# A change to a kernel

A Trainium2 kernel in Tile for eight cores. Each change is traced through the code before it is run; then its result is given, and at the end why.

## The reference

~~~python
import math
import jax, jax.numpy as jnp
from jax import lax
import numpy as np
D_MODEL = 1024
BATCH = 1
SEQ = 512
DEPTH = 1
ATTN_HEAD_DIM = 64
ATTN_Q_HEADS = 16
ATTN_KV_HEADS = 2
ATTN_GROUP = ATTN_Q_HEADS // ATTN_KV_HEADS
ATTN_WIDTH = ATTN_Q_HEADS * ATTN_HEAD_DIM
ATTN_KV_WIDTH = ATTN_KV_HEADS * ATTN_HEAD_DIM
WINDOW = 128
ATTN_BLOCK = 128
HGRN_EXPAND = 128
HGRN_HEADS = D_MODEL // HGRN_EXPAND
HGRN_K = HGRN_EXPAND
HGRN_V = D_MODEL // HGRN_HEADS
HGRN_KEY_WIDTH = HGRN_HEADS * HGRN_K
HGRN_WIDTH = HGRN_HEADS * HGRN_V
CHUNK = 64
FFN_HIDDEN = -(-(8 * D_MODEL) // (3 * 256)) * 256
EPS = 1e-6
NEG_INF = -1e30
IN_SPLITS = (ATTN_WIDTH, ATTN_KV_WIDTH, ATTN_KV_WIDTH,
             HGRN_KEY_WIDTH, HGRN_KEY_WIDTH, HGRN_WIDTH, HGRN_WIDTH,
             D_MODEL, D_MODEL)
IN_WIDTH = sum(IN_SPLITS)
kernel_name = "hybrid_swa_sink_hgrn2_gated_block"
def rmsnorm(x, g):
    xf = x.astype(jnp.float32)
    y = xf * lax.rsqrt(jnp.mean(xf * xf, axis=-1, keepdims=True) + EPS)
    return (y * g.astype(jnp.float32)).astype(x.dtype)
def split_columns(p):
    idx = np.cumsum(np.array(IN_SPLITS))[:-1].tolist()
    return jnp.split(p, idx, axis=-1)
def sliding_window_sink_attention(q, k, v, sinks):
    B, S = q.shape[0], q.shape[1]
    nb = S // ATTN_BLOCK
    qb = q.reshape(B, nb, ATTN_BLOCK, ATTN_KV_HEADS, ATTN_GROUP, ATTN_HEAD_DIM)
    kb = k.reshape(B, nb, ATTN_BLOCK, ATTN_KV_HEADS, ATTN_HEAD_DIM)
    vb = v.reshape(B, nb, ATTN_BLOCK, ATTN_KV_HEADS, ATTN_HEAD_DIM)
    def with_prev(t):
        prev = jnp.concatenate([jnp.zeros_like(t[:, :1]), t[:, :-1]], axis=1)
        return jnp.concatenate([prev, t], axis=2)
    kw, vw = with_prev(kb), with_prev(vb)
    scale = 1.0 / math.sqrt(ATTN_HEAD_DIM)
    scores = jnp.einsum('bnqhgd,bnkhd->bnhgqk', qb, kw).astype(jnp.float32) * scale
    qi = jnp.arange(ATTN_BLOCK)[:, None]
    kj = jnp.arange(2 * ATTN_BLOCK)[None, :]
    rel = qi + ATTN_BLOCK - kj
    key_pos = jnp.arange(nb)[:, None, None] * ATTN_BLOCK - ATTN_BLOCK + kj[None]
    valid = (rel >= 0)[None] & (rel < WINDOW)[None] & (key_pos >= 0)
    scores = jnp.where(valid[None, :, None, None], scores, NEG_INF)
    sink = jnp.broadcast_to(
        sinks.astype(jnp.float32).reshape(1, 1, ATTN_KV_HEADS, ATTN_GROUP, 1, 1),
        scores.shape[:-1] + (1,))
    probs = jax.nn.softmax(jnp.concatenate([scores, sink], axis=-1), axis=-1)[..., :-1]
    out = jnp.einsum('bnhgqk,bnkhd->bnqhgd', probs.astype(v.dtype), vw)
    return out.reshape(B, S, ATTN_WIDTH)
def hgrn2_chunkwise(q, k, v, log_f):
    B, S, H, K = q.shape
    V = v.shape[-1]
    n = S // CHUNK
    def to_chunks(t):
        return t.reshape(B, n, CHUNK, H, t.shape[-1]).transpose(1, 0, 3, 2, 4)
    causal = jnp.tril(jnp.ones((CHUNK, CHUNK), dtype=bool))
    def step(state, inp):
        qc, kc, vc, gc = inp
        b = jnp.cumsum(gc, axis=2)
        b_mid = b[:, :, CHUNK // 2 - 1:CHUNK // 2]
        b_last = b[:, :, -1:]
        a = jnp.einsum('bhck,bhsk->bhcs', qc * jnp.exp(b - b_mid), kc * jnp.exp(b_mid - b))
        a = jnp.where(causal, a, 0.0)
        o = (jnp.einsum('bhcs,bhsv->bhcv', a, vc)
             + jnp.einsum('bhck,bhkv->bhcv', qc * jnp.exp(b), state))
        state = (jnp.exp(b_last)[:, :, 0, :, None] * state
                 + jnp.einsum('bhsk,bhsv->bhkv', kc * jnp.exp(b_last - b), vc))
        return state, o
    s0 = jnp.zeros((B, H, K, V), jnp.float32)
    _, o = lax.scan(step, s0, (to_chunks(q), to_chunks(k), to_chunks(v), to_chunks(log_f)))
    return o.transpose(1, 0, 3, 2, 4).reshape(B, S, H, V)
def hgrn2_branch(hq, hf, hi, hg, lb, norm_g):
    B, S = hq.shape[0], hq.shape[1]
    fp = hf.astype(jnp.float32)
    log_f = jnp.log(lb + (1.0 - lb) * jax.nn.sigmoid(fp))
    k = (1.0 - lb) * jax.nn.sigmoid(-fp)
    q = jax.nn.silu(hq.astype(jnp.float32))
    shp_k = (B, S, HGRN_HEADS, HGRN_K)
    o = hgrn2_chunkwise(q.reshape(shp_k), k.reshape(shp_k),
                        hi.astype(jnp.float32).reshape(B, S, HGRN_HEADS, HGRN_V),
                        log_f.reshape(shp_k))
    o = o * lax.rsqrt(jnp.mean(o * o, axis=-1, keepdims=True) + EPS)
    o = o.reshape(B, S, HGRN_WIDTH) * norm_g.astype(jnp.float32)
    o = o * jax.nn.sigmoid(hg.astype(jnp.float32))
    return o.astype(hq.dtype)
def setup_float32(seed: int = 0) -> dict:
    key = jax.random.key(0)
    ks = jax.random.split(key, 20)
    D, F = D_MODEL, FFN_HIDDEN
    nrm = lambda k, shape, fan_in: jax.random.normal(k, shape, jnp.float32) * fan_in ** -0.5
    gain = lambda k, shape: 1.0 + 0.05 * jax.random.normal(k, shape, jnp.float32)
    return {
        "x": jax.random.normal(ks[0], (BATCH, SEQ, D), jnp.float32),
        "norm_mix_g": gain(ks[1], (DEPTH, D)),
        "w_in": nrm(ks[2], (DEPTH, D, IN_WIDTH), D),
        "b_in": 0.01 * jax.random.normal(ks[3], (DEPTH, IN_WIDTH), jnp.float32),
        "attn_sinks": 0.5 * jax.random.normal(ks[4], (DEPTH, ATTN_Q_HEADS), jnp.float32),
        "hgrn_lb_logits": gain(ks[5], (DEPTH + 1, HGRN_KEY_WIDTH)),
        "hgrn_norm_g": gain(ks[6], (DEPTH, HGRN_WIDTH)),
        "w_branch_attn": nrm(ks[7], (DEPTH, ATTN_WIDTH, D), ATTN_WIDTH),
        "w_branch_hgrn": nrm(ks[8], (DEPTH, HGRN_WIDTH, D), HGRN_WIDTH),
        "w_out": nrm(ks[9], (DEPTH, D, D), D),
        "norm_ffn_g": gain(ks[10], (DEPTH, D)),
        "w_ffn_gate": nrm(ks[11], (DEPTH, D, F), D),
        "w_ffn_up": nrm(ks[12], (DEPTH, D, F), D),
        "w_ffn_down": nrm(ks[13], (DEPTH, F, D), F),
        "norm_final_g": gain(ks[14], (D,)),
    }
def reference_float32(x, norm_mix_g, w_in, b_in, attn_sinks, hgrn_lb_logits, hgrn_norm_g,
              w_branch_attn, w_branch_hgrn, w_out, norm_ffn_g, w_ffn_gate, w_ffn_up,
              w_ffn_down, norm_final_g):
    lb_all = jnp.cumsum(jax.nn.softmax(hgrn_lb_logits.astype(jnp.float32), axis=0), axis=0)
    h = x
    for layer in range(DEPTH):
        u = rmsnorm(h, norm_mix_g[layer])
        p = jnp.einsum('bsd,de->bse', u, w_in[layer]) + b_in[layer]
        aq, ak, av, hq, hf, hi, hg, gate_a, gate_b = split_columns(p)
        y_attn = sliding_window_sink_attention(aq, ak, av, attn_sinks[layer])
        y_hgrn = hgrn2_branch(hq, hf, hi, hg, lb_all[layer], hgrn_norm_g[layer])
        ya = jnp.einsum('bse,ed->bsd', y_attn, w_branch_attn[layer])
        yb = jnp.einsum('bse,ed->bsd', y_hgrn, w_branch_hgrn[layer])
        merged = jax.nn.sigmoid(gate_a) * ya + jax.nn.sigmoid(gate_b) * yb
        h = h + jnp.einsum('bsd,de->bse', merged, w_out[layer])
        u = rmsnorm(h, norm_ffn_g[layer])
        z = (jax.nn.silu(jnp.einsum('bsd,df->bsf', u, w_ffn_gate[layer]))
             * jnp.einsum('bsd,df->bsf', u, w_ffn_up[layer]))
        h = h + jnp.einsum('bsf,fd->bsd', z, w_ffn_down[layer])
    return rmsnorm(h, norm_final_g)
_drawn_inputs = setup_float32
def setup_float32(seed=0):
    import zlib
    import numpy as np
    out = dict(_drawn_inputs(seed))
    spreads = {}
    factors = {'b_in': 5.456, 'attn_sinks': 8.0, 'hgrn_lb_logits': 8.0, 'hgrn_norm_g': 3.5}
    for name, (base, spread) in spreads.items():
        noise = np.random.default_rng([zlib.crc32(name.encode()), seed]).standard_normal(out[name].shape)
        drawn = base * np.exp(spread * noise) if base else spread * noise
        out[name] = __import__('jax').numpy.asarray(drawn.astype(out[name].dtype))
    for name, factor in factors.items():
        out[name] = (out[name] * factor).astype(out[name].dtype)
    return out
def setup_inputs():
    return {k: jnp.asarray(v).astype(jnp.bfloat16) for k, v in setup_float32(0).items()}
def reference(**inputs):
    out = reference_float32(**{k: v.astype(jnp.float32) for k, v in inputs.items()})
    return jax.tree.map(lambda v: v.astype(jnp.bfloat16), out)
~~~

## The kernel

This version passes the check below. Parts that the changes do not touch are left out, as marked.

~~~python
from concourse import mybir
import concourse.bass as bass
BF = mybir.dt.bfloat16
F32 = mybir.dt.float32
U8 = mybir.dt.uint8
ACTF = mybir.ActivationFunctionType
OP = mybir.AluOpType
AX = mybir.AxisListType
EPS = 1e-6
LNEXP = "natural_log_exp_and_others"
NEG = -1e30
def input_shard_spec():
# ... lines 13 to 22 left out
def kernel(tc, ins, outs):
    nc = tc.nc
    V, S, P, T = nc.vector, nc.scalar, nc.gpsimd, nc.tensor
    G = [list(range(8))]
    ET = mybir.EngineType
    with (
        tc.sbuf_pool(name="sb", bufs=1) as sb,
        tc.sbuf_pool(name="wk", bufs=2) as wk,
        tc.psum_pool(name="psA", bufs=6) as psA,
        tc.psum_pool(name="psB", bufs=2) as psB,
        tc.manual_schedule(engines={ET.Activation, ET.PE, ET.DVE, ET.Pool}),
    ):
        def mm_tile(name, shape=(128, 512)):
            return psA.tile(list(shape), F32, name=name, tag="mm")
        def tp_tile(name):
            return psB.tile([128, 1024], BF, name=name, tag="tp")
        pidg = nc.gpsimd.partition_id()
# ... lines 40 to 43 left out
        pid = nc.sync.partition_id()
        bin_ = ins["b_in"]
        kvo = pidg // 4 * 64
        ident = sb.tile([128, 128], BF, name="ident")
        P.memset(ident[:], 0.0)
        P.affine_select(out=ident[:], in_=ident[:], compare_op=OP.not_equal, fill=1.0, base=0,
# ... lines 50 to 52 left out
        rowF = sb.tile([1, 128], BF, name="rowF")
        S.preload_act_table_set(LNEXP)
        S.dma_start(out=rows1[:], in_=ins["norm_mix_g"][0].rearrange("(k p) -> k p", p=128))
        S.dma_start(out=rows[9:11, :], in_=ins["hgrn_lb_logits"][:, :])
        S.dma_start(out=rows[8:9, :], in_=ins["hgrn_norm_g"][:, :])
        b6 = bin_[0, 1280:7424].rearrange("(j c) -> j c", c=1024)
        P.dma_start(out=rows[0:6, :], in_=b6[:, bass.ds(pidg * 128, 128)])
        P.dma_start(out=rows[6:7, :], in_=bin_[:, bass.ds(pidg * 128, 128)])
        P.dma_start(out=rows[7:8, :].rearrange("p (a c) -> p a c", a=2),
                    in_=bin_[:, 1024:1280].rearrange("p (a c) -> p a c", a=2)[:, :, bass.ds(kvo, 64)])
        bv = sb.tile([128, 128], BF, name="bv")
        P.dma_start(out=bv[:], in_=bin_[:, bass.ds(pidg * 128 + 3328, 128)].to_broadcast([128, 128]))
        sinks = sb.tile([128, 2], BF, name="sinks")
        wi = ins["w_in"][0].rearrange("(k p) e -> p k e", p=128)
        def wslice(name, off):
            t = sb.tile([128, 8, 128], BF, name=name, tag=name)
            nc.sync.dma_start(out=t[:], in_=wi[:, :, bass.ds(pid * 128 + off, 128)])
            return t
        def colslice(name, src):
            t = sb.tile([128, 8, 128], BF, name=name)
            nc.sync.dma_start(out=t[:], in_=ins[src][0].rearrange("(k p) e -> p k e", p=128)[:, :, bass.ds(pid * 128, 128)])
# ... lines 74 to 76 left out
        nc.sync.dma_start(out=sinks[:], in_=ins["attn_sinks"][:, :].to_broadcast([128, 2]))
# ... lines 78 to 82 left out
        nc.sync.dma_start(out=rowF[:], in_=ins["norm_ffn_g"][:, :])
        w_gb = wslice("w_gb", 6400)
        w_ga = wslice("w_ga", 5376)
# ... lines 86 to 88 left out
        nc.sync.dma_start(out=xc[:], in_=ins["x"][0].rearrange("(t p) d -> p t d", p=128)[:, :, bass.ds(pid * 128, 128)])
        w_o = colslice("w_o", "w_out")
        w_g = sb.tile([128, 8, 352], BF, name="w_g")
        w_u = sb.tile([128, 8, 352], BF, name="w_u")
        w_d = sb.tile([128, 3, 1024], BF, name="w_d")
        gfin = sb.tile([128, 256], BF, name="gfin")
        nc.sync.dma_start(out=w_g[:], in_=ins["w_ffn_gate"][0].rearrange("(k p) e -> p k e", p=128))
        nc.sync.dma_start(out=w_u[:], in_=ins["w_ffn_up"][0].rearrange("(k p) e -> p k e", p=128))
        nc.sync.dma_start(out=gfin[:], in_=ins["norm_final_g"][:].rearrange("(j f) -> j f", j=4)
                          .unsqueeze(0).to_broadcast([32, 4, 256]))
        warm = sb.tile([128, 512], BF, name="warm")
        V.memset(warm[:], 0.0)
        eps = sb.tile([128, 1], F32, name="eps")
        V.memset(eps[:], EPS)
        wps = mm_tile("wps")
        for i in range(5):
            T.matmul(wps[:], lhsT=warm[:, 0:128], rhs=warm[:], start=True, stop=True)
        kz = sb.tile([128, 2, 512], BF, name="kz", tag="kz")
        V.memset(kz[:], 0.0)
        ones_m = sb.tile([128, 128], BF, name="ones_m")
# ... lines 109 to 115 stand in the diff
        P.memset(rmask[:, :, 0:1], 0.0)
        aT = sb.tile([128, 4, 128], BF, name="aT")
        P.memset(aT[:], 0.0)
        cm = sb.tile([128, 128], BF, name="cm")
        P.memset(cm[:], 1.0)
        P.affine_select(out=cm[:], in_=cm[:], compare_op=OP.is_ge, fill=0.0, base=0,
                        pattern=[[1, 128]], channel_multiplier=-1)
        P.memset(cm[0:64, 64:128], 0.0)
        cmu = sb.tile([128, 4, 128], U8, name="cmu")
        P.tensor_copy(cmu[:], cm[:].unsqueeze(1).to_broadcast([128, 4, 128]))
        amask = sb.tile([128, 2, 256], BF, name="amask")
        P.memset(amask[:], 0.0)
        P.affine_select(out=amask[:], in_=amask[:], compare_op=OP.is_ge, fill=NEG, base=-1,
                        pattern=[[0, 2], [1, 256]], channel_multiplier=-1)
        P.affine_select(out=amask[:], in_=amask[:], compare_op=OP.is_ge, fill=NEG, base=128,
                        pattern=[[0, 2], [-1, 256]], channel_multiplier=1)
        amask0 = sb.tile([128, 2, 160], BF, name="amask0")
# ... lines 133 to 143 left out
        vec1_ps = mm_tile("vec_ps")
        T.matmul(vec1_ps[:, 0:8], lhsT=rows1[:], rhs=ident[0:8, 0:8], start=True, stop=True)
        tpx = [(psB if q < 2 else psA).tile([128, 2, 512], BF, name="tpx", tag="tp" if q < 2 else "mm")
               for q in range(4)]
        def sq(eng, t):
            j = wk.tile([128, 1024], BF, name="j")
            if eng is S:
                S.activation(j[:], xt[t][:, 0:1024], ACTF.Square, accum_out=ssq[:, t:t + 1])
            else:
                V.scalar_tensor_tensor(j[:], xt[t][:, 0:1024], 1.0, xt[t][:, 0:1024], OP.mult, OP.mult,
                                       accum_out=ssq[:, t:t + 1])
        def xT(t):
            for k in KORD:
                T.transpose(tpx[k // 2][:, k % 2, 128 * t:128 * t + 128], xt[t][:, 128 * k:128 * k + 128], ident[:])
        def evac(k, eng):
            if eng is S:
                S.activation(uT[:, k, :], tpx[k // 2][:, k % 2, :], ACTF.Copy, scale=g1[:, k:k + 1])
            else:
                V.tensor_scalar(uT[:, k, :], tpx[k // 2][:, k % 2, :], g1[:, k:k + 1], None, OP.mult)
# ... lines 163 to 171 left out
        vec_ps = mm_tile("vec_ps")
        T.matmul(vec_ps[:, 0:11], lhsT=rows[:], rhs=ident[0:11, 0:11], start=True, stop=True)
# ... lines 174 to 177 left out
        S.activation(rst[:], ssq[:], ACTF.Ln, bias=eps[:], scale=1.0 / 1024)
        S.activation(rst[:], rst[:], ACTF.Exp, scale=-0.5)
        for t in range(4):
            V.tensor_scalar(dg[:, t, :], ident[:], rst[:, t:t + 1], None, OP.mult)
# ... lines 182 to 190 left out
        p_hf = mm_tile("p_hf")
        rb_ps = mm_tile("rb_ps")
        for i, k in enumerate(KHF):
            T.matmul(p_hf[:], lhsT=w_hf[:, k, :], rhs=uT[:, k, :], start=(i == 0), stop=(i == 7))
            if i == 4:
                for t in range(4):
                    T.matmul(rb_ps[:, 128 * t:128 * t + 128], lhsT=ones_m[:], rhs=dg[:, t, :], start=True, stop=True)
        S.activation(rb[:], rb_ps[:], ACTF.Copy)
        lbs = sb.tile([128, 2], F32, name="lbs")
        S.activation(rbb[:], rb_ps[:], ACTF.Copy)
        S.activation(dd[:], dd[:], ACTF.Exp, scale=-1.0)
        S.activation(dd[:], dd[:], ACTF.Ln, bias=1.0)
        S.activation(lbs[:], dd[:], ACTF.Exp, scale=-1.0)
# ... lines 204 to 206 left out
        nvec = sb.tile([128, 6], F32, name="nvec")
        V.tensor_scalar(nvec[:], vec[:, 0:6], -1.0, None, OP.mult)
        def sigmoid(out, e, src, neg_bias):
            S.activation(e, src, ACTF.Exp, bias=neg_bias, scale=-1.0)
            S.activation(e, e, ACTF.Ln, bias=1.0)
            S.activation(out, e, ACTF.Exp, scale=-1.0)
        uNt = [sb.tile([128, 1152], BF, name=f"un{q}", tag=f"x{q}") for q in range(4)]
        uN = [uNt[k // 2][:, 512 * (k % 2):512 * (k % 2) + 512] for k in range(8)]
        nomlb = sb.tile([128, 1], F32, name="nomlb")
        t_hf = sb.tile([128, 512], F32, name="t_hf", tag="b")
        V.tensor_tensor(t_hf[:], p_hf[:], rb[:], OP.mult)
        P.tensor_tensor(uN[6], uT[:, 6, :], rbb[:], OP.mult)
        P.tensor_tensor(uN[7], uT[:, 7, :], rbb[:], OP.mult)
        p_hq = mm_tile("p_hq")
        for k in range(8):
            T.matmul(p_hq[:], lhsT=w_hq[:, k, :], rhs=uT[:, k, :], start=(k == 0), stop=(k == 7))
        sig = sb.tile([128, 512], F32, name="sig", tag="sig")
        sigmoid(sig[:], t_hf[:], t_hf[:], nvec[:, 1:2])
        V.tensor_scalar(nomlb[:], omlb, -1.0, None, OP.mult)
        for k in range(4):
            V.tensor_tensor(uN[k], uT[:, k, :], rbb[:], OP.mult)
        logf = sb.tile([128, 512], F32, name="logf", tag="logf")
        S.activation(logf[:], sig[:], ACTF.Ln, bias=lb, scale=omlb)
        kk_ = sb.tile([128, 512], BF, name="kk", tag="kk")
        P.tensor_scalar(kk_[:], sig[:], nomlb[:], omlb, OP.mult, OP.add)
        t_hq = sb.tile([128, 512], F32, name="t_hq", tag="d")
        V.tensor_tensor(t_hq[:], p_hq[:], rb[:], OP.mult)
        sq_ = sb.tile([128, 512], F32, name="sq", tag="sq")
        sigmoid(sq_[:], sq_[:], t_hq[:], nvec[:, 0:1])
        V.tensor_tensor(uN[4], uT[:, 4, :], rbb[:], OP.mult)
        V.tensor_tensor(uN[5], uT[:, 5, :], rbb[:], OP.mult)
        def proj(name, w, ks=range(8), ps=None):
            if ps is None:
                ps = mm_tile(name)
            for k in ks:
                T.matmul(ps[:], lhsT=w(k), rhs=uN[k], start=(k == 0), stop=(k == 7))
            return ps
        p_vh = mm_tile("p_vh")
        for t in range(4):
            for k in range(8):
                T.matmul(p_vh[:, 128 * t:128 * t + 128], lhsT=uT[:, k, 128 * t:128 * t + 128], rhs=w_v[:, k, :],
                         start=(k == 0), stop=(k == 7))
        vh = sb.tile([128, 4, 128], BF, name="vh")
        def vh_cp(t):
            V.scalar_tensor_tensor(vh[:, t, :], p_vh[:, 128 * t:128 * t + 128], rst[:, t:t + 1], bv[:],
                                   OP.mult, OP.add)
        b = sb.tile([128, 512], F32, name="b", tag="b")
        V.tensor_tensor_scan(b[:], rmask[:].rearrange("p a c -> p (a c)"), logf[:], 0.0, OP.mult, OP.add)
        b3 = b[:].rearrange("p (c s) -> p c s", s=64)
        d = sb.tile([128, 8, 64], F32, name="dd_", tag="kz2")
        V.tensor_tensor(d[:], b3, b3[:, :, 31:32].to_broadcast([128, 8, 64]), OP.subtract)
        df = d[:].rearrange("p c s -> p (c s)")
        al = sb.tile([128, 7], F32, name="al")
        V.tensor_tensor(al[:].unsqueeze(2), d[:, 0:7, 63:64], b3[:, 1:8, 31:32], OP.add)
        E1 = sb.tile([128, 512], BF, name="E1", tag="E1")
        E2 = sb.tile([128, 512], BF, name="E2", tag="E2")
        S.activation(E2[:], df, ACTF.Exp, scale=-1.0)
        S.activation(E1[:], df, ACTF.Exp)
        S.activation(al[:], al[:], ACTF.Exp)
# ... lines 266 to 268 left out
        V.scalar_tensor_tensor(qs[:], t_hq[:], b_hq, sq_[:], OP.add, OP.mult)
        V.tensor_tensor(kt[:], kk_[:], E2[:], OP.mult)
        vh_cp(0)
        w_k = sb.tile([128, 8, 2, 64], BF, name="w_k", tag="w_k")
        P.tensor_copy(w_k[:, :, 0, :], w_kv[:, :, 0, bass.ds(kvg, 64)])
        P.tensor_copy(w_k[:, :, 1, :], w_kv[:, :, 1, bass.ds(kvg, 64)])
        for am in (amask, amask0):
            P.tensor_scalar(am[:, :, 0], sinks[:], 8.0, None, OP.mult)
        p_aq = proj("p_aq", lambda k: w_aq[:, k, :])
        wk_ = lambda k: w_k[:, k, :, :].rearrange("p a c -> p (a c)")
        w_hg_ = lambda k: w_hg[:, k, :]
        p_hg = proj("p_hg", w_hg_, range(3))
        kTt = sb.tile([128, 4, 128], BF, name="kTt")
        tp = tp_tile("tpk")
        for p in range(4):
            T.transpose(tp[:, 128 * p:128 * p + 128], kt[:, 128 * p:128 * p + 128], ident[:])
        V.tensor_copy(kTt[:].rearrange("p a c -> p (a c)"), tp[:, 0:512])
        for t in range(1, 4):
            vh_cp(t)
        V.tensor_tensor(qt[:], qs[:], E1[:], OP.mult)
        proj("p_hg", w_hg_, range(3, 8), p_hg)
        qa = sb.tile([128, 512], BF, name="qa")
        S.activation(qa[:], p_aq[:], ACTF.Identity, bias=b_aq)
# ... lines 292 to 301 stand in the diff
        yh = sb.tile([128, 512], BF, name="yh")
        t1 = sb.tile([128, 512], F32, name="t1", tag="sq")
        sga = sb.tile([128, 512], BF, name="sga")
        sgb = sb.tile([128, 512], BF, name="sgb")
        St = sb.tile([128, 7, 128], BF, name="St")
        Tc = sb.tile([128, 7, 128], F32, name="Tc")
        py, po, U, sc, pT, tpps = {}, {}, {}, {}, {}, {}
        def a_score(n):
            k0 = 32 if n == 0 else 1
            nk = 160 if n == 0 else 256
            pss = mm_tile("pss")
            s_ = pss[:, 0:2 * nk].rearrange("p (h k) -> p h k", h=2)
            am = amask0 if n == 0 else amask
            T.matmul(s_[:, :, 0:k0], lhsT=ident[:], rhs=am[:, :, 0:k0], start=True, stop=True)
            T.matmul(s_[:, :, k0:nk], lhsT=ident[:], rhs=am[:, :, k0:nk], start=True, stop=False)
            T.matmul(s_[:, :, k0:nk], lhsT=qa[:, 128 * n:128 * n + 128],
                     rhs=kz[:, :, 128 * (n + 1) - nk + k0:128 * (n + 1)], start=False, stop=True)
            sc[n] = s_
        def a_exp(n):
            nk = 160 if n == 0 else 256
            mx = wk.tile([128, 2], F32, name="mx", bufs=4)
            V.tensor_reduce(mx[:], sc[n], AX.X, OP.max)
            nm = wk.tile([128, 2], F32, name="nm", bufs=4)
            V.tensor_scalar(nm[:], mx[:], -0.125, None, OP.mult)
            for hd in range(2):
                S.activation(pp[n][:, hd, 256 - nk:256], sc[n][:, hd, :], ACTF.Exp, bias=nm[:, hd:hd + 1], scale=0.125)
        def a_tr(n, eng=None, copy=True):
            tpp = tpps[n] = tp_tile("tpp")
            for hd in range(2):
                for kb in range(2):
                    T.transpose(tpp[:, 256 * hd + 128 * kb:256 * hd + 128 * kb + 128],
                                pp[n][:, hd, 128 * kb:128 * kb + 128], ident[:])
            if copy:
                a_tc(n)
        def a_tc(n):
            pT[n] = wk.tile([128, 2, 2, 128], BF, name="pT", bufs=4)
            V.tensor_copy(pT[n][:].rearrange("p a b c -> p (a b c)"), tpps[n][:, 0:512])
        def a_pv(n):
            h, i0 = n // 2, 128 * (n % 2)
            if n % 2 == 0:
                py[h] = mm_tile("py")
            for c0, blocks in ((0, [(va[:, n, :], 1)] + ([(vp[:, n - 1, :], 0)] if n > 0 else [])),
                               (256, [(ones_m[:, 0:64], 1), (ones_m[:, 0:64], 0)])):
                for i, (w_, kb) in enumerate(blocks):
                    for hd in range(2):
                        T.matmul(py[h][64 * hd:64 * hd + 64, c0 + i0:c0 + i0 + 128], lhsT=w_, rhs=pT[n][:, hd, kb, :],
                                 start=(i == 0), stop=(i == len(blocks) - 1))
        def a_norm(h, f=None, *a):
            rl = wk.tile([128, 256], F32, name="rl")
            S.activation(rl[:], py[h][:, 256:512], ACTF.Ln)
            if f is not None:
                f(*a)
            S.activation(rl[:], rl[:], ACTF.Exp, scale=-1.0)
            V.tensor_tensor(ya_t[:, 256 * h:256 * h + 256], py[h][:, 0:256], rl[:], OP.mult)
        def v_t():
            S.activation(vT[:], p_k[64:128, :], ACTF.Identity, bias=b_k[64:128, :])
            tpv = tp_tile("tpv")
            for t in range(4):
                T.transpose(tpv[:, 64 * t:64 * t + 64], vT[:, 128 * t:128 * t + 128], ident[0:64, 0:64])
# ... lines 361 to 365 left out
        def u_mm():
            U[0], U[1] = mm_tile("U"), mm_tile("U")
            for p in range(4):
                for e in range(2):
                    T.matmul(U[e][:, 128 * p:128 * p + 128], lhsT=kTt[64 * e:64 * e + 64, p, :],
                             rhs=vh[64 * e:64 * e + 64, p, :], start=True, stop=True)
        def state(c):
# ... lines 373 to 375 left out
            else:
                V.scalar_tensor_tensor(Tc[:, c, :], Tc[:, c - 1, :], al[:, c - 1:c], uc, OP.mult, OP.add)
        def state_s(c):
            if c % 2:
                P.tensor_scalar(St[:, c, :], Tc[:, c, :], al[:, c:c + 1], None, OP.mult)
                return
            S.activation(St[:, c, :], Tc[:, c, :], ACTF.Copy, scale=al[:, c:c + 1])
        osq, lr = {}, {}
        def h_out(h):
            po[h] = mm_tile("po")
            for p in (2 * h, 2 * h + 1):
                o0 = 128 * (p % 2)
                T.matmul(po[h][:, o0:o0 + 128], lhsT=vh[:, p, :], rhs=aT[:, p, :], start=True, stop=False)
                for e in range(2):
# ... lines 390 to 392 left out
                    T.matmul(po[h][:, o0 + 64 * e:o0 + 64 * e + 64], lhsT=St[:, c - 1, :],
                             rhs=qt[:, 64 * c:64 * c + 64], start=False, stop=(e == 1))
            osq[h] = wk.tile([128, 256], BF, name="osq")
            S.activation(osq[h][:], po[h][:, 0:256], ACTF.Square)
        pms = {}
        def h_stat1m(h):
            pms[h] = psB.tile([128, 512], F32, name="pm", tag="tp")
            T.matmul(pms[h][:, 0:256], lhsT=oneD[:], rhs=osq[h][:], start=True, stop=True)
        def h_stat1a(h):
            lr[h] = wk.tile([128, 256], F32, name="lr")
            S.activation(lr[h][:], pms[h][:, 0:256], ACTF.Ln, bias=eps[:])
            S.activation(lr[h][:], lr[h][:], ACTF.Exp, scale=-0.5)
        def t1_(h):
            sl = slice(256 * h, 256 * h + 256)
            V.scalar_tensor_tensor(t1[:, sl], po[h][:, 0:256], vec[:, 8:9], lr[h][:], OP.mult, OP.mult)
        def yh_(h):
            sl = slice(256 * h, 256 * h + 256)
            P.tensor_tensor(yh[:, sl], t1[:, sl], sg[:, sl], OP.mult)
        Ya = [sb.tile([128, 8, 256], BF, name=f"Ya{h}") for h in range(2)]
        Yh = [sb.tile([128, 8, 256], BF, name=f"Yh{h}") for h in range(2)]
        Mg = [sb.tile([128, 8, n], BF, name=f"Mg{h}") for h, n in enumerate((128, 128, 128, 128))]
        Hg = [sb.tile([128, 8, n], BF, name=f"Hg{h}") for h, n in enumerate((128, 128, 128, 128))]
# ... lines 415 to 424 stand in the diff
                inc = cc.remote_dma_broadcast_einops(dst, src, remote_sem=s, **kw)
                cc.wait_inc(s, inc, acquire=[dst if sync is None else sync])
            AGP = "R p f -> S p R f"
# ... lines 428 to 433 stand in the diff
                         rhs=qt[:, 128 * p:128 * p + 128], start=True, stop=True)
            sgf = sb.tile([128, 512], F32, name="sgf", tag="b")
            S.activation(sgf[:], p_hg[:], ACTF.Exp, bias=nvec[:, 3:4], scale=-1.0)
            S.activation(sgf[:], sgf[:], ACTF.Ln, bias=1.0)
            for c in range(3):
                state(c)
                state_s(c)
            S.activation(sg[:], sgf[:], ACTF.Exp, scale=-1.0)
            V.copy_predicated(aT[:].rearrange("p a c -> p (a c)"), cmu[:].rearrange("p a c -> p (a c)"), ps_a[:])
            for c in range(3, 7):
                state(c)
                state_s(c) if c % 2 else None
            p_k = proj("p_k", wk_, range(5))
            h_out(0)
            proj("p_k", wk_, range(5, 8), p_k)
            state_s(4)
            state_s(6)
            V.tensor_scalar(kz[0:64, 0, :], p_k[0:64, :], b_k[0:64, :], None, OP.add)
# ... lines 452 to 454 left out
            p_gb = mm_tile("p_g")
            def gb(lo, hi):
                proj("p_g", w_gb_, range(lo, hi), p_gb)
# ... lines 458 to 472 left out
            bcast(Yh[0][:], yh[:, 0:256], repeat=AGP)
# ... lines 474 to 479 left out
            a_exp(3)
            a_tc(0)
            a_tc(1)
            gbf = sb.tile([128, 512], F32, name="gbf", tag="logf")
            gaf = sb.tile([128, 512], F32, name="gaf", tag="kz2")
            S.activation(gbf[:], p_gb[:], ACTF.Exp, bias=nvec[:, 5:6], scale=-1.0)
            t1_(1)
            yh_(1)
            bcast(Yh[1][:], yh[:, 256:512], repeat=AGP)
            a_tr(2)
            a_pv(0)
            a_pv(1)
            a_tr(3)
            def gbl():
                S.activation(gbf[:], gbf[:], ACTF.Ln, bias=1.0)
            a_norm(0, gbl)
# ... lines 496 to 524 stand in the diff
                ps = psB.tile([128, 512], F32, name="wps", tag="tp")
                for _ in range(n):
                    T.matmul(ps[:], lhsT=warm[:, 0:128], rhs=warm[:], start=True, stop=True)
            def branch(w, src, o, n):
                pb = mm_tile("pb")
                for r in range(8):
                    T.matmul(pb[:, 0:n], lhsT=w[:, r, :], rhs=src[:, r, o:o + n], start=(r == 0), stop=(r == 7))
                return pb
            tbs = {}
            def merge_b(i):
                lo, n = PCS[i]
                pb = branch(w_bh, Yh[lo // 256], lo % 256, n)
                t_b = tbs[i] = wk.tile([128, 256], F32, name="t_b")
                V.tensor_tensor(t_b[:, 0:n], sgb[:, lo:lo + n], pb[:, 0:n], OP.mult)
            def merge_a(i):
                lo, n = PCS[i]
                sl = slice(lo, lo + n)
                pa = branch(w_ba, Ya[lo // 256], lo % 256, n)
                t_a = wk.tile([128, 256], F32, name="t_a")
                V.tensor_tensor(t_a[:, 0:n], sga[:, sl], pa[:, 0:n], OP.mult)
                V.tensor_tensor(mT[:, sl], t_a[:, 0:n], tbs[i][:, 0:n], OP.add)
                bcast(Mg[i][:], mT[:, sl], repeat=AGP)
            hT = sb.tile([128, 512], BF, name="hT", tag="E1")
            hgT = sb.tile([128, 512], BF, name="hgT", tag="E2")
            rh = sb.tile([128, 512], F32, name="rh", tag="sig")
            hsq = sb.tile([128, 512], BF, name="hsq", tag="kk")
            def h_mm(i):
                lo, n = PCS[i]
                sl = slice(lo, lo + n)
                ph = mm_tile("ph")
                for a in range(n // 128):
                    T.matmul(ph[:, 128 * a:128 * a + 128], lhsT=xc[:, lo // 128 + a, :], rhs=ident[:],
                             start=(a == 0), stop=False, skip_group_check=True)
                for r in range(8):
                    T.matmul(ph[:, 0:n], lhsT=w_o[:, r, :], rhs=Mg[i][:, r, :], start=False, stop=(r == 7),
                             skip_group_check=True)
                V.tensor_scalar(hgT[:, sl], ph[:, 0:n], gF[:], None, OP.mult)
                bcast(Hg[i][:], hgT[:, sl], repeat=AGP)
                S.activation(hsq[:, sl], ph[:, 0:n], ACTF.Square)
                S.activation(hT[:, sl], ph[:, 0:n], ACTF.Copy)
            def h_stat():
# ... lines 566 to 625 stand in the diff
                    bcast(Rc[t][:], pay, rearrange=A2A)
            outv = outs[0][0].rearrange("(t r a) (j f) -> t (a j) r f", t=4, r=8, j=4)
            accs, fss, fos = {}, {}, {}
# ... lines 629 to 639 stand in the diff
                fs = fss[ts] = wk.tile([128, 1], F32, name="fs", bufs=4)
                S.activation(fj[0:n], accs[ts][0:n, 0:256], ACTF.Square, accum_out=fs[0:n])
            def f_out(ts):
                n = 64 * len(ts)
                acc, fs = accs[ts], fss[ts]
                ptot = psB.tile([128, 512], F32, name="ptot", tag="tp")
                T.matmul(ptot[0:n, 0:1], lhsT=bsum[0:n].rearrange("p a c -> p (a c)")[:, 0:n], rhs=fs[0:n],
                         start=True, stop=True)
                fr = wk.tile([128, 1], F32, name="fr")
                S.activation(fr[0:n], ptot[0:n, 0:1], ACTF.Ln, bias=eps[0:n, :], scale=1.0 / 1024)
                S.activation(fr[0:n], fr[0:n], ACTF.Exp, scale=-0.5)
                fo = wk.tile([128, 256], BF, name="fo", bufs=3)
                V.scalar_tensor_tensor(fo[0:n], acc[0:n, 0:256], fr[0:n], gfin[0:n], OP.mult, OP.mult)
                fos[ts] = fo
            def f_send(ts, t):
# ... lines 655 to 731 stand in the diff
~~~

## The check

Each version is built for the chip and then run in the instruction-level simulator with its race detector on. The run must end, and the outputs must be finite and agree with the reference within bounds. A version can fail by a data race, a semaphore race, a deadlock, NaN or inf, wrong values, a read of memory that it has not written, or a refusal by the build. The simulator fills memory that was never written with NaN and refuses most reads of bytes that still belong to an earlier tile. Tile gives a tile its slot at its first write; tiles of one tag take their slots in the order in which the code first writes them, while other ready work may be reordered; a deadlock over slots is found when the kernel is built. The race detector takes semaphore waits and drains, with what follows from them, as order. Queue order serves between TensorE's matmuls and transposes, except in the row-tile case below; on another engine it does not order a compute instruction's write after an earlier compute instruction's read, whatever the distance. It also counts as data races, when nothing orders them, two engines on one PSUM bank and 32-partition quadrant, reads included; two matmuls from different row tiles of one tiling mode into one bank and quadrant; and two Pool instructions in which different Q7 cores both read or both write the same 16 partitions, the cores being counted from each operand's start partition. A wait on an engine's compute instruction covers its earlier compute instructions. Most reads of SBUF or PSUM bytes last written under another tensor's name are refused, padding included.

## Change 1, to the kernel above

~~~diff
--- before.py
+++ after.py
@@ -109,7 +109,19 @@
         V.memset(ones_m[:], 1.0)
         oneD = sb.tile([128, 128], BF, name="oneD")
         V.memset(oneD[:], 1.0 / 128)
-        pidv = nc.vector.partition_id()
+        selj = sb.tile([128, 4, 16, 4], BF, name="selj")
+        bsum = sb.tile([128, 32, 4], F32, name="bsum")
+        idf = sb.tile([128, 16], F32, name="idf")
+        i4 = sb.tile([128, 32], F32, name="i4")
+        selh = sb.tile([128, 2, 16, 4], BF, name="selh")
+        V.tensor_reduce(idf[:], ident[:].rearrange("p (r a) -> p a r", a=16), AX.X, OP.add)
+        V.tensor_reduce(i4[:], ident[:].rearrange("p (a j) -> p a j", j=4), AX.X, OP.add)
+        V.memset(selj[:], 0.0)
+        for j in range(4):
+            V.tensor_copy(selj[:, j, :, j:j + 1], idf[:].unsqueeze(2))
+        V.tensor_copy(bsum[:], i4[:].unsqueeze(2).to_broadcast([128, 32, 4]))
+        for q in range(2):
+            V.tensor_copy(selh[:, q], ident[:].rearrange("p (j q a) -> p q a j", q=2, a=16)[:, q])
         kvg = pidg // 4 * 64
         rmask = sb.tile([128, 8, 64], F32, name="rmask")
         P.memset(rmask[:], 1.0)
@@ -292,10 +304,6 @@
         va = sb.tile([128, 4, 64], BF, name="va")
         vp = sb.tile([128, 3, 64], BF, name="vp")
         vT = sb.tile([64, 512], BF, name="vT")
-        selj = sb.tile([128, 4, 16, 4], BF, name="selj")
-        bsum = sb.tile([128, 32, 4], F32, name="bsum")
-        idf = sb.tile([128, 16], F32, name="idf")
-        i4 = sb.tile([128, 32], F32, name="i4")
         sg = sb.tile([128, 512], BF, name="sg")
         gF = sb.tile([128, 1], F32, name="gF")
         ya_t = sb.tile([128, 512], BF, name="ya_t")
@@ -415,10 +423,11 @@
         Sg = sb.tile([128, 512], BF, name="Sg")
         Rc = [sb.tile([128, 1024], BF, name=f"Rc{t}") for t in range(3)]
         Rc3 = [sb.tile([128, n], BF, name=f"Rc3{i}") for i, n in enumerate((512, 512))]
+        Rh = sb.tile([128, 512], BF, name="Rh")
         Fo = [sb.tile([128, 8, 256], BF, name=f"Fo{t}") for t in range(2)]
         P.memset(Sg[:], 0.0)
-        shared = [y[:] for y in (*Ya, *Yh, *Mg, *Hg, Sg, *Rc, *Rc3, *Fo)]
-        with tc.collective(replica_groups=G, shared_outs=shared, sems=22) as cc:
+        shared = [y[:] for y in (*Ya, *Yh, *Mg, *Hg, Sg, Rh, *Rc, *Rc3, *Fo)]
+        with tc.collective(replica_groups=G, shared_outs=shared, sems=23) as cc:
             si = iter(cc.sems)
             def bcast(dst, src, sync=None, **kw):
                 s = next(si)
@@ -428,6 +437,9 @@
             w_gb_ = lambda k: w_gb[:, k, :]
             w_ga_ = lambda k: w_ga[:, k, :]
             u_mm()
+            gF_ps = tp_tile("gF_ps")[:, 0:2]
+            T.transpose(gF_ps[:, 0:1], rowF[:], ident[0:1, 0:1])
+            V.tensor_copy(gF[:], gF_ps[:, 0:1])
             ps_a = mm_tile("ps_a")
             for p in range(4):
                 T.matmul(ps_a[:, 128 * p:128 * p + 128], lhsT=kt[:, 128 * p:128 * p + 128],
@@ -496,29 +508,20 @@
             bcast(Ya[0][:], ya_t[:, 0:256], repeat=AGP)
             S.activation(sgb[:], gbf[:], ACTF.Exp, scale=-1.0)
             a_pv(2)
-            p_ga = mm_tile("p_g")
+            p_ga = [mm_tile("p_g") for h in range(2)]
             def ga(h, lo, hi):
                 for k in range(lo, hi):
-                    T.matmul(p_ga[:, 256 * h:256 * h + 256], lhsT=w_ga[:, k, :], rhs=uN[k][:, 256 * h:256 * h + 256],
+                    T.matmul(p_ga[h][:, 0:256], lhsT=w_ga[:, k, :], rhs=uN[k][:, 256 * h:256 * h + 256],
                              start=(k == 0), stop=(k == 7))
             ga(0, 0, 4)
             a_pv(3)
             a_norm(1)
             bcast(Ya[1][:], ya_t[:, 256:512], repeat=AGP)
             ga(0, 4, 8)
-            ga(1, 0, 8)
-            gF_ps = tp_tile("gF_ps")[:, 0:2]
-            T.transpose(gF_ps[:, 0:1], rowF[:], ident[0:1, 0:1])
-            V.tensor_copy(gF[:], gF_ps[:, 0:1])
-            V.tensor_reduce(idf[:], ident[:].rearrange("p (r a) -> p a r", a=16), AX.X, OP.add)
-            V.tensor_reduce(i4[:], ident[:].rearrange("p (a j) -> p a j", j=4), AX.X, OP.add)
-            V.memset(selj[:], 0.0)
-            for j in range(4):
-                V.tensor_copy(selj[:, j, :, j:j + 1], idf[:].unsqueeze(2))
-            V.tensor_copy(bsum[:], i4[:].unsqueeze(2).to_broadcast([128, 32, 4]))
-            for h in range(2):
+            def sga_(h):
                 sl = slice(256 * h, 256 * h + 256)
-                sigmoid(sga[:, sl], gaf[:, sl], p_ga[:, sl], nvec[:, 4:5])
+                sigmoid(sga[:, sl], gaf[:, sl], p_ga[h][:, 0:256], nvec[:, 4:5])
+            sga_(0)
             mT = sb.tile([128, 512], BF, name="mT", tag="qs")
             PCS = ((0, 128), (128, 128), (256, 128), (384, 128))
             def keep_warm(n):
@@ -566,60 +569,77 @@
                 pst = psB.tile([128, 512], F32, name="pst", tag="tp")
                 T.matmul(pst[:], lhsT=ones_m[:], rhs=hsq[:], start=True, stop=True)
                 srow = sb.tile([1, 512], BF, name="srow")
-                V.tensor_copy(srow[:, 0:256], pst[0:1, 0:256])
-                V.tensor_copy(srow[:, 256:512], pst[0:1, 256:512])
+                S.activation(srow[:], pst[0:1, :], ACTF.Copy)
                 bcast(Sg[0:8, :], srow[:], repeat="R p f -> S (R p) f", sync=Sg[:])
             zT = sb.tile([128, 3, 512], BF, name="zT", tag="w_kv")
             MS = (128, 128, 96)
-            def ffn_mm(i, m):
-                n = PCS[i][1]
-                pgu = mm_tile("pgu")
-                for e, w in enumerate((w_g, w_u)):
-                    for r in range(8):
-                        T.matmul(pgu[0:MS[m], n * e:n * e + n], lhsT=w[:, r, 128 * m:128 * m + MS[m]], rhs=Hg[i][:, r, :],
-                                 start=(r == 0), stop=(r == 7))
-                return pgu
+            def gu(key, m, pieces=None):
+                pieces = pieces or (key,)
+                n = 128 * len(pieces)
+                ps = pgu[key, m] = mm_tile("pgu")
+                for q, i in enumerate(pieces):
+                    for e, w in enumerate((w_g, w_u)):
+                        c0 = n * e + 128 * q
+                        for r in range(8):
+                            T.matmul(ps[0:MS[m], c0:c0 + 128], lhsT=w[:, r, 128 * m:128 * m + MS[m]], rhs=Hg[i][:, r, :],
+                                     start=(r == 0), stop=(r == 7))
             def rstd_h():
                 pr_ = psB.tile([128, 512], F32, name="pr", tag="tp")
                 T.matmul(pr_[:], lhsT=ones_m[:], rhs=Sg[:], start=True, stop=True)
                 S.activation(rh[:], pr_[:], ACTF.Ln, bias=eps[:], scale=1.0 / 1024)
                 S.activation(rh[:], rh[:], ACTF.Exp, scale=-0.5)
             ab_tags = iter(("d", "logf", "b", "kz", "w_k", "kz2") * 2)
-            def ffn_scale(i, m, pgu):
-                lo, n = PCS[i]
+            SPAN = {0: (0, 256), 2: (256, 128), 3: (384, 128)}
+            pgu, abt, prt, et, st_ = {}, {}, {}, {}, {}
+            def ff_sc(key, m):
+                lo, n = SPAN[key]
                 pm_ = MS[m]
-                tag = next(ab_tags)
-                ab = sb.tile([128, 2, 256], F32, name="ab", tag=tag)
-                V.tensor_tensor(ab[0:pm_, :, 0:n], pgu[0:pm_, 0:2 * n].rearrange("p (e c) -> p e c", e=2),
+                ab = abt[key, m] = sb.tile([128, 2, 256], F32, name="ab", tag=next(ab_tags))
+                V.tensor_tensor(ab[0:pm_, :, 0:n], pgu[key, m][0:pm_, 0:2 * n].rearrange("p (e c) -> p e c", e=2),
                                 rh[0:pm_, lo:lo + n].unsqueeze(1).to_broadcast([pm_, 2, n]), OP.mult)
-                return ab
-            def ffn_act(i, m, ab):
-                lo, n = PCS[i]
-                pm_ = MS[m]
-                s1_ = wk.tile([128, 256], BF, name="s1_", bufs=3)
-                S.activation(s1_[0:pm_, 0:n], ab[0:pm_, 0, 0:n], ACTF.Silu)
-                V.tensor_tensor(zT[0:pm_, m, lo:lo + n], s1_[0:pm_, 0:n], ab[0:pm_, 1, 0:n], OP.mult)
+            def ff_pr(key, m):
+                n, pm_ = SPAN[key][1], MS[m]
+                pr = prt[key, m] = wk.tile([128, 256], F32, name="pr_", bufs=3)
+                ab = abt[key, m]
+                V.tensor_tensor(pr[0:pm_, 0:n], ab[0:pm_, 0, 0:n], ab[0:pm_, 1, 0:n], OP.mult)
+            def ff_e(key, m):
+                n, pm_ = SPAN[key][1], MS[m]
+                e = et[key, m] = wk.tile([128, 256], F32, name="e_", bufs=3)
+                S.activation(e[0:pm_, 0:n], abt[key, m][0:pm_, 0, 0:n], ACTF.Exp, scale=-1.0)
+            def ff_l(key, m):
+                n, pm_ = SPAN[key][1], MS[m]
+                e = et[key, m]
+                S.activation(e[0:pm_, 0:n], e[0:pm_, 0:n], ACTF.Ln, bias=1.0)
+            def ff_s(key, m):
+                n, pm_ = SPAN[key][1], MS[m]
+                e = et[key, m]
+                S.activation(e[0:pm_, 0:n], e[0:pm_, 0:n], ACTF.Exp, scale=-1.0)
+            def ff_z(key, m):
+                (lo, n), pm_ = SPAN[key], MS[m]
+                V.tensor_tensor(zT[0:pm_, m, lo:lo + n], et[key, m][0:pm_, 0:n], prt[key, m][0:pm_, 0:n], OP.mult)
             pays = [sb.tile([128, 1152], BF, name="pay", tag=f"x{t}")[:, 0:1024] for t in range(4)]
-            def pay_zero():
-                for t in range(4):
-                    V.memset(pays[t], 0.0)
+            hx = sb.tile([128, 4, 128], BF, name="hx")
             def hxt(h):
                 tph = tp_tile("tph")
                 for i in range(2):
                     T.transpose(tph[:, 128 * i:128 * i + 128], hT[:, 256 * h + 128 * i:256 * h + 128 * i + 128], ident[:])
-                for i in range(2):
-                    V.tensor_copy(pays[2 * h + i][:, bass.ds(pidv * 128, 128)], tph[:, 128 * i:128 * i + 128])
+                V.tensor_copy(hx[:, 2 * h:2 * h + 2, :].rearrange("p a c -> p (a c)"), tph[:, 0:256])
             A2A = "R (S a) f -> S (R a) f"
-            def down(t, i, split=1):
+            def cp(eng, dst, src):
+                if eng is S:
+                    S.activation(dst, src, ACTF.Copy)
+                else:
+                    V.tensor_copy(dst, src)
+            def down(t, i, engs=(V,)):
                 pay = pays[t]
-                n = 512 // split
-                for c in range(split):
+                n = 512 // len(engs)
+                for c, eng in enumerate(engs):
                     ps = mm_tile("pd")
                     lo = 512 * i + n * c
                     for m in range(3):
                         T.matmul(ps[:, 0:n], lhsT=zT[0:MS[m], m, 128 * t:128 * t + 128],
                                  rhs=w_d[0:MS[m], m, lo:lo + n], start=(m == 0), stop=(m == 2))
-                    V.tensor_tensor(pay[:, lo:lo + n], ps[:, 0:n], pay[:, lo:lo + n], OP.add)
+                    cp(eng, pay[:, lo:lo + n], ps[:, 0:n])
                 if t == 3:
                     bcast(Rc3[i][:], pay[:, 512 * i:512 * i + 512], rearrange=A2A)
                 elif i == 1:
@@ -629,11 +649,16 @@
             def f_acc(ts, js=(0, 1, 2, 3)):
                 if js[0] == 0:
                     accs[ts] = mm_tile("acc")
+                    for i, t in enumerate(ts):
+                        for q in range(2):
+                            T.matmul(accs[ts][64 * i:64 * i + 64, 128 * q:128 * q + 128],
+                                     lhsT=selh[:, q].rearrange("p a j -> p (a j)"), rhs=Rh[:, 128 * t:128 * t + 128],
+                                     start=(q == 0), stop=False, skip_group_check=True)
                 for j in js:
                     for i, t in enumerate(ts):
                         src = Rc[t][:, 256 * j:256 * j + 256] if t < 3 else Rc3[j // 2][:, 256 * (j % 2):256 * (j % 2) + 256]
                         T.matmul(accs[ts][64 * i:64 * i + 64, 0:256], lhsT=selj[:, j].rearrange("p a j -> p (a j)"),
-                                 rhs=src, start=(j == 0), stop=(j == 3))
+                                 rhs=src, start=False, stop=(j == 3), skip_group_check=True)
             def f_sq(ts):
                 n = 64 * len(ts)
                 fj = wk.tile([128, 256], BF, name="fj")
@@ -655,77 +680,85 @@
                 F, p0 = Fo[t // 2], 64 * (t % 2)
                 q0 = 64 * ts.index(t)
                 bcast(F[p0:p0 + 64], fos[ts][q0:q0 + 64], repeat=AGP)
-                nc.sync.dma_start(out=outv[t], in_=F[p0:p0 + 64])
-            for i in (0, 2):
-                merge_b(i)
-                merge_b(i + 1)
-                merge_a(i)
-                merge_a(i + 1)
-            for i in range(4):
-                h_mm(i)
-            pgu, abt = {}, {}
-            pgu[0, 0] = ffn_mm(0, 0)
+            def f_store(eng, t):
+                eng.dma_start(out=outv[t], in_=Fo[t // 2][64 * (t % 2):64 * (t % 2) + 64])
+            merge_b(0)
+            merge_b(1)
+            ga(1, 0, 8)
+            sga_(1)
+            merge_a(0)
+            merge_a(1)
+            merge_b(2)
+            merge_a(2)
+            h_mm(0)
+            merge_b(3)
+            merge_a(3)
+            h_mm(1)
+            h_mm(2)
+            gu(0, 0, (0, 1))
+            h_mm(3)
+            gu(0, 1, (0, 1))
             h_stat()
-            pay_zero()
-            pgu[0, 1] = ffn_mm(0, 1)
-            pgu[0, 2] = ffn_mm(0, 2)
-            rstd_h()
+            gu(0, 2, (0, 1))
             S.dma_start(out=w_d[:, 0:2, :], in_=ins["w_ffn_down"][0][0:256, :].rearrange("(m p) d -> p m d", p=128))
             S.dma_start(out=w_d[0:96, 2, :], in_=ins["w_ffn_down"][0][256:352, :])
-            for m in range(3):
-                abt[0, m] = ffn_scale(0, m, pgu[0, m])
-            for m in range(3):
-                pgu[1, m] = ffn_mm(1, m)
-                abt[1, m] = ffn_scale(1, m, pgu[1, m])
-            S.preload_act_table(ACTF.Silu)
             hxt(0)
             hxt(1)
-            def gu(i, m):
-                pgu[i, m] = ffn_mm(i, m)
-            def sc_(i, m):
-                abt[i, m] = ffn_scale(i, m, pgu[i, m])
-            def act(*ms):
-                for i, m in ms:
-                    ffn_act(i, m, abt[i, m])
-            gu(2, 0)
-            act((0, 0), (0, 1), (0, 2))
-            sc_(2, 0)
-            gu(2, 1)
-            act((1, 0), (1, 1))
-            sc_(2, 1)
-            gu(2, 2)
-            act((1, 2), (2, 0))
-            sc_(2, 2)
+            bcast(Rh[:], hx[:].rearrange("p a c -> p (a c)"), rearrange=A2A)
+            rstd_h()
+            M3 = range(3)
+            for m in M3:
+                ff_sc(0, m)
+                ff_e(0, m)
+            for m in M3:
+                ff_pr(0, m)
+                ff_l(0, m)
+            for m in M3:
+                gu(2, m)
+            for m in M3:
+                ff_s(0, m)
+                ff_z(0, m)
+                ff_sc(2, m)
+                ff_e(2, m)
+            for m in M3:
+                ff_pr(2, m)
+                ff_l(2, m)
+            for m in M3:
+                ff_s(2, m)
             down(0, 0)
-            act((2, 1), (2, 2))
             down(0, 1)
-            gu(3, 0)
-            sc_(3, 0)
-            act((3, 0),)
+            for m in M3:
+                ff_z(2, m)
             down(1, 0)
             down(1, 1)
-            gu(3, 1)
-            sc_(3, 1)
-            act((3, 1),)
-            gu(3, 2)
-            sc_(3, 2)
-            act((3, 2),)
-            S.preload_act_table_set(LNEXP)
-            down(2, 0)
+            for m in M3:
+                gu(3, m)
+            for m in M3:
+                ff_sc(3, m)
+                ff_e(3, m)
+                ff_l(3, m)
+                ff_s(3, m)
+                ff_pr(3, m)
+                ff_z(3, m)
             f_acc((0, 1))
             f_sq((0, 1))
-            down(2, 1)
-            down(3, 0)
-            down(3, 1, 2)
+            down(2, 0)
             f_out((0, 1))
             f_send((0, 1), 0)
             f_send((0, 1), 1)
+            down(2, 1)
+            down(3, 0, (S,))
+            down(3, 1, (V, S))
+            f_store(S, 0)
+            f_store(S, 1)
             f_acc((2,))
             f_sq((2,))
             f_out((2,))
             f_send((2,), 2)
+            f_store(nc.sync, 2)
             f_acc((3,), (0, 1))
             f_acc((3,), (2, 3))
             f_sq((3,))
             f_out((3,))
             f_send((3,), 3)
+            f_store(nc.sync, 3)
~~~

### Trace

1. Hunks, in order.
 - Constants: `pidv` goes. `selj`, `bsum`, `idf` and `i4` are built early from `ident`, and a new `selh` [128,2,16,4] is added.
 - Their old declarations go.
 - Collective: new shared tile `Rh` [128,512], `sems` 22→23.
 - `gF_ps` (psB, tag "tp") moves to just after `u_mm()`.
 - `p_ga` becomes two "mm" tiles; `sga_(h)` works per half.
 - `srow` is copied by ScalarE. `gu` packs pieces 0 and 1 into one bank. Silu becomes Exp/Ln/Exp through `ff_*`. `pays` lose the zeroing and the residual add. `hx` carries the residual into `Rh`. `down` takes engines.
 - `f_acc` starts from `selh` × `Rh`, then adds `selj` products with `start=False`.
 - `f_store` is split off `f_send`; the tail is reordered.

2. Constants. Is `ident` written before V reads it? `P.memset(ident...)` and the `affine_select` precede in the code, and Tile orders the cross-engine read. `idf[p,a]` sums `ident[p, 16r+a]`, giving 1 where p mod 16 = a. `i4` gives 1 where p//4 = a. `selj` is zeroed before its four strided copies, and `bsum` is fully written. `selh[:, q]` is [128,16,4], the same shape as the `ident` view indexed at q. It is 1 where p = 32j+16q+a. The only printed use of `pidv`, in `hxt`, is also gone; left-out lines cannot be checked.

3. Semaphores. `bcast` calls: Yh 2, Ya 2, Mg 4, Hg 4, Sg 1, Rh 1, Rc 3 (t=0..2 at i==1), Rc3 2, Fo 4. The sum is 23, equal to `sems=23`, each drawn once by `next(si)`.

4. `gF_ps` early. Its slot needs one of the two "tp" slots. The preceding printed user, `tpk`, is read by the `kTt` copy before this point, and `tpx` 0 and 1 are evacuated into `uT` earlier. The copy to `gF` directly follows the transpose, so the slot frees again. `rowF` comes from a sync DMA that nothing here holds back. `gF` is first read in `h_mm(0)`.

5. `p_ga` as two tiles. `p_ga[0]` is first written at `ga(0, 0, 4)`. By then `py[0]` has been read by `a_norm(0)`, and `po` 0 and 1 by `t1_`. `py[1]` stays live, so two banks are held among the printed tiles. `p_ga[1]` gets its slot only at `ga(1, 0, 8)`, after the `pb` tiles of `merge_b(0)` and `merge_b(1)`, which V drains at once. Does ACT now read a bank that PE writes? `sga_(0)` reads `p_ga[0]` after its last matmul, while `ga(1)` goes to another bank. `merge_a(0)` and `merge_a(1)` read `sga[:, 0:256]`, and `merge_a(2)` follows `sga_(1)`. `t_b` has two slots: live sets are {0,1}, {2}, {3}.

6. `gu(0, m, (0,1))`. n=256. First trip q=0,e=0 writes columns 0:128; then e=1 writes 256:384; q=1 writes 128:256 and 384:512. That is 512 fp32, one bank. Each `start` clears the written bits of the whole bank, but the earlier groups are complete and, per the Trainium skill's PSUM page, only bits are cleared, not data. `ff_sc(0,m)` reads `0:512` as (e c) with c=256, which matches c0 = 256e+128q. For keys 2 and 3 n=128, c0=128e, and `SPAN` gives (256,128) and (384,128).

7. "mm" slots in the FFN. Live at the peak: `ph` of `h_mm(3)` with pgu(0,0), then pgu(0,1), pgu(0,2). V and S drain `ph` before `h_stat`. `ff_sc(0,*)` precedes `gu(2,*)` in the code, so three are live again; `ff_sc(2,*)` precedes `down(0,0)`. `gu(3,*)` holds three until its `ff_sc`. `accs[(0,1)]` lives across `down(2,0)` only until `f_out`. No first write needs a slot whose last reader is printed later.

8. SBUF rotation. `e_`, three slots: (2,0) is the fourth tile, taken after `ff_z(0,0)` has read (0,0). `ff_e(3,0)` comes after all `ff_z(2,m)`. `pr_`: `ff_pr(2,0)` comes after the loop holding `ff_z(0,*)`, and `ff_pr(3,0)` after `ff_z(2,0)`. `ab` tags: key 0 takes d, logf, b; key 2 takes kz, w_k, kz2; key 3 takes d, logf, b, whose previous `ab` are read by `ff_e(0)` and `ff_pr(0)`. kz2 last held `gaf`, read through `sga_(1)`; logf last held `gbf`, read for `sgb`. Space growth is under 8 KiB; the total cannot be formed from the printed lines.

9. Silu. e = exp(-a), ln(1+e), exp(-that) is sigmoid(a); `pr` = a·b; the product equals silu(a)·b. Does a large -a overflow? `a` is a normalised projection of order one, far below 88. Exp, Ln, Copy and Square remain within the set preloaded as `LNEXP`, and the Silu preload is removed with its use.

10. `pays` without zeroing: does a send read unwritten bytes? For t=0, i=0 writes 0:512 and i=1 writes 512:1024, then the whole 1024 goes out; columns 1024:1152 are outside the slice. `down(3, 0, (S,))` writes 512 in one piece; `down(3, 1, (V, S))` writes 512:768 from V and 768:1024 from S, out of two PSUM tiles. The slot "x{t}" last held `uN`, whose last printed reader is `ga(1, 0, 8)`, before. `zT` for `down(0)` and `down(1)` comes from `ff_z(0)`, for `down(2)` from `ff_z(2)`, for `down(3)` from `ff_z(3)`, each printed before, and only `MS[m]` partitions are read.

11. Residual. `hx[p, t, c]` = h[128t+p, 128R+c] on core R. `hxt(0)` fills t 0,1 and `hxt(1)` t 2,3, so all bytes are written before the broadcast. With `A2A`, core S gets `Rh[16R+a, 128t+c]` = h[128t+16S+a, 128R+c]. Output row 4a+j, column 128q+c needs feature 256j+128q+c, so R=2j+q and partition 32j+16q+a. `selh` has exactly that one. The residual enters once, since the add in `down` is gone.

12. `f_acc` flags. For i=0: q=0, `start=True`, clears partitions 0..63 over the bank and writes 0:128; q=1 with `start=False` finds clear bits in 128:256 and overwrites. i=1 does the same on 64..127, other quadrants, so i=0 keeps its bits. The `selj` products then find set bits on 0:256 and accumulate. K is 128 everywhere, so no differing row tiles arise. For `(3,)` the second call with js (2,3) skips the opening and adds on.

13. psB tail: `pst` (read by S), `tph` twice (each read by V), `pr`, then `ptot`. Each reader is printed before the second following first write. `srow` is an ACT copy from partition 0 of `pst`, legal, and full.

14. Stores. `f_store(S, 0)` reads `Fo[0][0:64]`, after both sends of `(0,1)` and after the ACT copies of `down(3)`. ACT then holds until every core's `f_send` arrives; each send depends on `f_out((0,1))` and on the sends issued ahead of it, all printed earlier on every core, so no ring forms. Send 1 fills partitions 64:128, disjoint from store 0. `acquire=[dst]` orders each store after arrival. Stores 2 and 3 go to sync.

15. Weighing: no fault was found on the printed lines. The riskiest new access is `Rh` into `accs` with mixed start flags, closed by `start=(q == 0)` on each half of partitions, with the column halves disjoint. What is left is unseen lines and the space total. Forecast: the version passes.

Verdict before the run: it passes the check (chance of passing: 83 in 100).

### Result

The version passed the check.

## Why change 1 passed

A near version gave wrong values:

~~~text
AssertionError: relative error 6.980007e-01 > 2e-2
assert 0.698000702316632 < 0.02
~~~

From that version to this one:

~~~diff
--- before.py
+++ after.py
@@ -654,5 +654,5 @@
                             T.matmul(accs[ts][64 * i:64 * i + 64, 128 * q:128 * q + 128],
                                      lhsT=selh[:, q].rearrange("p a j -> p (a j)"), rhs=Rh[:, 128 * t:128 * t + 128],
-                                     start=True, stop=False, skip_group_check=True)
+                                     start=(q == 0), stop=False, skip_group_check=True)
                 for j in js:
                     for i, t in enumerate(ts):
~~~

The riskiest access is the new residual seed of `accs[ts]` in `f_acc`. Two `selh` matmuls fill columns 0:128 (q=0) and 128:256 (q=1) of one bank, then the `selj` products with `start=False` must add onto both.

The deciding rule is from the Trainium skill's PSUM page: a first matmul clears the written bits, not the data, over the whole 2 KiB bank on every quadrant it writes, and a later matmul without it adds where the bit is set and overwrites where it is clear.

`start=(q == 0)` keeps this right. q=0 clears the bits and sets 0:128; q=1 finds 128:256 clear and overwrites. The first `selj` product then adds on all 256 columns. For `ts=(0, 1)`, i=1 writes partitions 64:128, other quadrants, so i=0 keeps its bits.

The near version differs in one line, `start=True`. There q=1 clears the bits of 0:128, so the first `selj` product overwrites the residual in half of each 256-column slice. No hardware error goes with that; the run shows only "relative error 6.980007e-01 > 2e-2". The message names no tile, but the single differing line pins it. The loss on a chip is not run, but the page measures this behaviour on trn2.

The trace in hindsight. Step 12 decided it: q=1 "finds clear bits in 128:256 and overwrites", with i=0 and i=1 in separate quadrants. The near version's message bears on exactly that line. 

Recounts agree: 2+2+4+4+1+1+3+2+4 = 23 sends, and SBUF growth of about 6.75 KiB per partition before padding. Step 2 on `pidv` and step 8 on the space total rested partly on left-out lines, and step 9's "order one" size of `a` was an estimate. The pass settles space, slots, finite outputs and the ordering of the split stores for the build and the simulator; it does not show the size of `a`.

To carry over. When an accumulator is newly seeded by several matmuls into different columns of one PSUM bank and the same quadrants, and `start=False` matmuls issued after all the seeds must add onto all of those columns, check that only the first issued there has `start` set, since each further one clears the bits of the columns already seeded.
